# A change to a kernel

A Trainium2 kernel in Tile for eight cores. Each change is traced through the code before it is run; then its result is given, and at the end why.

## The inputs

From the reference program:

~~~python
D_MODEL = 1024
BATCH = 1
SEQ = 1024
DEPTH = 1
N_MIXERS = 2
N_HGRN = (DEPTH + N_MIXERS - 1) // N_MIXERS
N_CONV = DEPTH // N_MIXERS
HGRN_EXPAND = 128
HGRN_HEADS = D_MODEL // HGRN_EXPAND
HGRN_DK = HGRN_EXPAND
HGRN_FDIM = HGRN_HEADS * HGRN_DK
HGRN_DV = D_MODEL // HGRN_HEADS
HGRN_CHUNK = 64
CONV_WIDTH = 31
FFN_CONV_WIDTH = 3
D_FF = 2816
N_MOD = 6
EPS = 1e-6
kernel_name = "hybrid_hgrn2_conformer_convffn_adaln"
_drawn_inputs = setup_float32
def setup_float32(seed: int = 0) -> dict:
    key = jax.random.key(0)
    ks = jax.random.split(key, 24)
    D, F = D_MODEL, D_FF
    nrm = lambda k, shape, s: jax.random.normal(k, shape, jnp.float32) * s
    return {
        "x": nrm(ks[0], (BATCH, SEQ, D), 1.0),
        "c": nrm(ks[1], (BATCH, D), 1.0),
        "ada_w": nrm(ks[2], (DEPTH, D, N_MOD * D), 0.5 * D ** -0.5),
        "ada_b": nrm(ks[3], (DEPTH, N_MOD * D), 0.02),
        "pre_mix_g": 1.0 + nrm(ks[4], (DEPTH, D), 0.02),
        "post_mix_g": 1.0 + nrm(ks[5], (DEPTH, D), 0.02),
        "pre_ffn_g": 1.0 + nrm(ks[6], (DEPTH, D), 0.02),
        "post_ffn_g": 1.0 + nrm(ks[7], (DEPTH, D), 0.02),
        "hgrn_w_in": nrm(ks[8], (N_HGRN, D, 2 * HGRN_FDIM + 2 * D), D ** -0.5),
        "hgrn_lb_logits": nrm(ks[9], (DEPTH + 1, HGRN_FDIM), 1.0),
        "hgrn_gnorm_g": 1.0 + nrm(ks[10], (N_HGRN, HGRN_DV), 0.02),
        "hgrn_w_out": nrm(ks[11], (N_HGRN, D, D), D ** -0.5),
        "conv_w_in": nrm(ks[12], (N_CONV, D, 2 * D), D ** -0.5),
        "conv_b_in": nrm(ks[13], (N_CONV, 2 * D), 0.02),
        "conv_dw_w": nrm(ks[14], (N_CONV, CONV_WIDTH, D), CONV_WIDTH ** -0.5),
        "conv_dw_b": nrm(ks[15], (N_CONV, D), 0.02),
        "conv_ln_g": 1.0 + nrm(ks[16], (N_CONV, D), 0.02),
        "conv_ln_b": nrm(ks[17], (N_CONV, D), 0.02),
        "conv_w_out": nrm(ks[18], (N_CONV, D, D), D ** -0.5),
        "conv_b_out": nrm(ks[19], (N_CONV, D), 0.02),
        "ffn_w_up": nrm(ks[20], (DEPTH, D, 2 * F), D ** -0.5),
        "ffn_dw_w": nrm(ks[21], (DEPTH, FFN_CONV_WIDTH, 2 * F), FFN_CONV_WIDTH ** -0.5),
        "ffn_dw_b": nrm(ks[22], (DEPTH, 2 * F), 0.02),
        "ffn_w_down": nrm(ks[23], (DEPTH, F, D), F ** -0.5),
    }
def setup_float32(seed=0):
    import zlib
    import numpy as np
    out = dict(_drawn_inputs(seed))
    spreads = {}
    factors = {'pre_mix_g': 7.453,
     'post_mix_g': 8.0,
     'pre_ffn_g': 20.739,
     'post_ffn_g': 34.09,
     'hgrn_gnorm_g': 8.0,
     'ffn_dw_b': 21.505}
    for name, (base, spread) in spreads.items():
        noise = np.random.default_rng([zlib.crc32(name.encode()), seed]).standard_normal(out[name].shape)
        drawn = base * np.exp(spread * noise) if base else spread * noise
        out[name] = __import__('jax').numpy.asarray(drawn.astype(out[name].dtype))
    for name, factor in factors.items():
        out[name] = (out[name] * factor).astype(out[name].dtype)
    return out
def setup_inputs():
    return {k: jnp.asarray(v).astype(jnp.bfloat16) for k, v in setup_float32(0).items()}
~~~

## The kernel

This version passes the check below.

~~~python
from concourse import mybir
import concourse.bass as bass
from concourse.libnrt import PhysicalAddress, get_dma_mask_from_physical
from concourse.replica_groups import logical_to_physical_core_id
dt = mybir.dt
BF, F32 = dt.bfloat16, dt.float32
ACT = mybir.ActivationFunctionType
ALU = mybir.AluOpType
EPS = 1e-6
GROUP = [list(range(8))]
def input_shard_spec():
    return {}
def bc(ap, axis, n):
    ap = ap.unsqueeze(axis)
    shape = list(ap.shape)
    shape[axis] = n
    return ap.to_broadcast(shape)
def kernel(tc, ins, outs):
    nc = tc.nc
    v, s, g, t, sp = nc.vector, nc.scalar, nc.gpsimd, nc.tensor, nc.sync
    x = ins["x"][0]
    ada = ins["ada_w"][0]
    w_in = ins["hgrn_w_in"][0]
    wu_d = ins["ffn_w_up"][0]
    wd_d = ins["ffn_w_down"][0]
    out = outs[0][0]
    act = s.activation
    pid = sp.partition_id()
    pid_v = v.partition_id()
    pid_s = s.partition_id()
    P = tc.sbuf_pool(name="P", bufs=1)
    p = P.__enter__()
    PS = tc.psum_pool(name="PS", bufs=1)
    ps = PS.__enter__()
    M = tc.sbuf_pool(name="M", bufs=1)
    m = M.__enter__()
    def pst(shape, dty, name, tag):
        return ps.tile(shape, dty, name=name, tag=tag, bufs={"pj": 3, "kv": 2}.get(tag, 1))
    def dep(inst, prev, cls):
        tc.add_manual_dep(inst.ins, prev.ins.name, mybir.DependencyInfo(cls, mybir.DependencyReason.DATA), reason="order")
        return inst
    def after(inst, prev):
        return dep(inst, prev, mybir.DependencyClass.NoSync)
    dma_chain = []
    def wload(dst, src, gate=None, depth=2):
        d = sp.dma_start(out=dst, in_=src)
        if gate is not None:
            dep(d, gate, mybir.DependencyClass.Sync)
        elif len(dma_chain) >= depth:
            dep(d, dma_chain[-depth], mybir.DependencyClass.Sync)
        if dma_chain:
            after(d, dma_chain[-1])
        dma_chain.append(d)
    NLE = "natural_log_exp_and_others"
    tab0 = s.preload_act_table_set(NLE)
    xr = m.tile([128, 1024], BF, name="xr")
    xh = m.tile([32, 1024], BF, name="xh")
    xn = m.tile([128, 1024], BF, name="xn")
    xnT = [m.tile([128, 8, 64], BF, name=f"xnT{i}") for i in range(2)]
    for h in range(2):
        sp.dma_start(out=xr[h * 64 : (h + 1) * 64, :], in_=x[bass.ds(pid * 64 + h * 512, 64), :])
    crow = p.tile([1, 128], BF, name="crow")
    sp.dma_start(out=crow[:], in_=ins["c"][0][bass.ds(pid * 128, 128)].unsqueeze(0))
    adaA = m.tile([128, 2048], BF, name="adaA")
    sp.dma_start(out=adaA[:], in_=ada[bass.ds(pid * 128, 128), 0:2048])
    adaB = m.tile([128, 4096], BF, name="adaB")
    w4 = [m.tile([128, 8, 128], BF, name=f"w4_{n}") for n in range(4)]
    def w4src(n):
        return w_in[:, bass.ds(pid * 128 + n * 1024, 128)].rearrange("(k p) c -> p k c", p=128)
    rowA = p.tile([112, 128], BF, name="rowA")
    rowB = p.tile([88, 128], BF, name="rowB")
    rowC = p.tile([59, 128], BF, name="rowC")
    dww = ins["ffn_dw_w"][0]
    def rows(dst, lo, src, eng):
        n = src.shape[0] // 128
        eng.dma_start(out=dst[lo : lo + n, :], in_=src.rearrange("(k p) -> k p", p=128))
    sp.dma_start(out=rowC[57:59, :], in_=ins["hgrn_lb_logits"][:, bass.ds(pid * 128, 128)])
    sp.dma_start(out=w4[1][:], in_=w4src(1))
    ident = p.tile([128, 128], BF, name="ident")
    v.memset(ident[:], 1.0)
    g.affine_select(out=ident[:], in_=ident[:], pattern=[[-1, 128]], compare_op=ALU.is_equal, fill=0.0, base=0, channel_multiplier=1)
    rows(rowC, 0, ins["ada_b"][0], g)
    rows(rowC, 48, ins["pre_mix_g"][0], g)
    rows(rowC, 56, ins["hgrn_gnorm_g"][0], g)
    g.dma_start(out=xh[:], in_=x.rearrange("(b t) d -> b t d", t=64)[:, 62:64, :])
    rows(rowA, 0, ins["post_mix_g"][0], g)
    rows(rowA, 8, ins["pre_ffn_g"][0], g)
    rows(rowA, 16, ins["post_ffn_g"][0], g)
    rows(rowA, 24, ins["ffn_dw_b"][0], g)
    rows(rowA, 68, dww[2], g)
    rows(rowB, 0, dww[0], g)
    rows(rowB, 44, dww[1], g)
    hT = [m.tile([128, 8, 8, 64], BF, name=f"hT{i}") for i in range(2)]
    def tl(name, dty=BF, shape=(128, 512)):
        return m.tile(list(shape), dty, name=name, bufs=2)
    epst = p.tile([128, 1], F32, name="epst")
    v.memset(epst[:], EPS)
    one1 = p.tile([1, 1], BF, name="one1")
    v.memset(one1[:], 1.0)
    ones = p.tile([128, 128], BF, name="ones")
    v.memset(ones[:], 1.0)
    mhalf = p.tile([128, 4], F32, name="mhalf")
    v.memset(mhalf[:], -0.5)
    hmask = p.tile([128, 16], BF, name="hmask")
    v.memset(hmask[:], 1.0)
    v.memset(hmask[:, 0:2], 0.0)
    MS = tc.manual_schedule(engines={mybir.EngineType.PE})
    MS.__enter__()
    cps = pst([128, 1], F32, "cps", "tp")
    t.matmul(cps[:], crow[:], one1[:], start=True, stop=True)
    cT = p.tile([128, 2], F32, name="cT")
    v.tensor_copy(cT[:, 0:1], cps[:])
    v.tensor_scalar(cT[:, 1:2], cps[:], -80.0, None, ALU.max)
    ce = p.tile([128, 1], F32, name="ce")
    after(act(ce[:], cT[:, 1:2], ACT.Exp, scale=-1.0), tab0)
    v.tensor_scalar(ce[:], ce[:], 1.0, None, ALU.add)
    v.reciprocal(ce[:], ce[:])
    cond = p.tile([128, 1], BF, name="cond")
    v.tensor_mul(cond[:], cT[:, 0:1], ce[:])
    def matvec(adat, nj, name, tag="tp", prev=None):
        mp = pst([128, nj], F32, name + "ps", tag)
        for j in range(nj):
            a = t.matmul(mp[:, j : j + 1], adat[:, j * 128 : (j + 1) * 128], cond[:], start=True, stop=True)
            if prev is not None and j == 0:
                after(a, prev)
        mine = p.tile([128, nj], F32, name=name)
        v.tensor_copy(mine[:], mp[:])
        return mine, p.tile([128, 8, nj], F32, name=name + "e")
    ssx = m.tile([128, 3], F32, name="ssx")
    jx = xn
    after(act(jx[:, 0:512], xr[:, 0:512], ACT.Square, accum_out=ssx[:, 0:1]), tab0)
    v.scalar_tensor_tensor(jx[:, 512:1024], xr[:, 512:1024], 1.0, xr[:, 512:1024], ALU.mult, ALU.mult, accum_out=ssx[:, 1:2])
    v.tensor_add(ssx[:, 2:3], ssx[:, 0:1], ssx[:, 1:2])
    act(ssx[:, 2:3], ssx[:, 2:3], ACT.Ln, bias=epst[:], scale=1.0 / 1024)
    act(ssx[:, 2:3], ssx[:, 2:3], ACT.Exp, scale=-0.5)
    v.tensor_scalar(xn[:], xr[:], ssx[:, 2:3], None, ALU.mult)
    xnp = [pst([128, 4, 128], BF, "xnp", "pj") for _ in range(2)]
    for k in range(4):
        t.transpose(xnp[0][:, k, :], xn[:, k * 128 : (k + 1) * 128], ident[:])
    m1, m1e = matvec(adaA, 16, "mod1")
    for k in range(4, 8):
        t.transpose(xnp[1][:, k - 4, :], xn[:, k * 128 : (k + 1) * 128], ident[:])
    v.tensor_copy(xnT[0][:, 0:4, :], xnp[0][:, :, 0:64])
    s.copy(xnT[0][:, 4:8, :], xnp[1][:, :, 0:64])
    v.tensor_copy(xnT[1][:, 0:4, :], xnp[0][:, :, 64:128])
    xnT1 = s.copy(xnT[1][:, 4:8, :], xnp[1][:, :, 64:128])
    def modsum(every, nj, off, name):
        mod = p.tile([128, nj], F32, name=name + "s")
        v.tensor_reduce(mod[:], every[:].rearrange("p r j -> p j r"), mybir.AxisListType.X, ALU.add)
        v.tensor_add(mod[:], mod[:], pC[:, off : off + nj])
        return mod
    def bcast(cc, dst, srct, sem):
        return cc.remote_dma_broadcast_einops(dst, srct, remote_sem=sem, repeat="R p f -> S p R f")
    hTf = [hT[i][:].rearrange("p r k t -> p r (k t)") for i in range(2)]
    with tc.collective(replica_groups=GROUP, shared_outs=[m1e[:], hT[0][:], hT[1][:]], sems=3, stream="ag") as cc:
        n0 = bcast(cc, m1e[:], m1[:], cc.sems[0])
        n1 = bcast(cc, hTf[0], xnT[0][:].rearrange("p k t -> p (k t)"), cc.sems[1])
        n2 = bcast(cc, hTf[1], xnT[1][:].rearrange("p k t -> p (k t)"), cc.sems[2])
        cc.wait_inc(cc.sems[0], n0, acquire=[m1e[:]])
        cc.wait_inc(cc.sems[1], n1, acquire=[hT[0][:]])
        cc.wait_inc(cc.sems[2], n2, acquire=[hT[1][:]])
    pC = p.tile([128, 59], F32, name="pC")
    tpc = pst([128, 59], BF, "tpc", "tp")
    t.transpose(tpc[:], rowC[:], ident[0:59, 0:59])
    v.tensor_copy(pC[:], tpc[:])
    xT = [p.tile([128, 8, 66], BF, name=f"xT{h}") for h in range(2)]
    xp = pst([128, 8, 128], BF, "xp", "op")
    for k in range(8):
        (t.transpose(xp[:, k, :], xr[:, k * 128 : (k + 1) * 128], ident[:]))
    for h in range(2):
        s.copy(xT[h][:, :, 2:66], xp[:, :, h * 64 : (h + 1) * 64])
    def warmup(n, tag="op"):
        warm = pst([128, 512], F32, "warm", tag)
        for i in range(n):
            t.matmul(warm[:], ones[:], warm_rhs[0], start=True, stop=True)
    warm_rhs = [xr[:, 0:512]]
    mod1 = modsum(m1e, 16, 0, "mod1")
    G1 = p.tile([128, 8], F32, name="G1")
    v.scalar_tensor_tensor(G1[:], mod1[:, 8:16], 1.0, pC[:, 48:56], ALU.add, ALU.mult)
    sh1 = p.tile([128, 8], BF, name="sh1")
    v.tensor_copy(sh1[:], mod1[:, 0:8])
    pbias = [p.tile([128, 1], F32, name=f"pbias{n}") for n in range(4)]
    def prep_br(n):
        br = pst([128, 1], F32, "br", ("tp", "tp", "ao", "kv")[n])
        for k in range(8):
            t.matmul(br[:], w4[n][:, k, :], sh1[:, k : k + 1], start=(k == 0), stop=(k == 7))
        T["br", n] = br
    def prep_w(n):
        if n != 1:
            return g.tensor_mul(w4[n][:], w4[n][:], bc(G1[:], 2, 128))
        for k in range(8):
            last = v.tensor_scalar(w4[n][:, k, :], w4[n][:, k, :], G1[:, k : k + 1], None, ALU.mult)
        return last
    def prep_pb(n):
        v.tensor_copy(pbias[n][:], T["br", n][:])
    T = {}
    warmup(1, "ao")
    prep_br(1)
    warmup(2, "ao")
    gate = prep_w(1)
    prep_pb(1)
    wload(w4[2][:], w4src(2), gate=xnT1)
    wload(w4[0][:], w4src(0))
    wload(w4[3][:], w4src(3))
    wload(adaB[:], ada[bass.ds(pid * 128, 128), 2048:6144])
    wo = p.tile([128, 8, 1024], BF, name="wo", tag="wo")
    for k in range(0, 8, 2):
        wload(wo[:, k : k + 2, :], ins["hgrn_w_out"][0, k * 128 : (k + 2) * 128, :].rearrange("(k p) c -> p k c", p=128))
    wu0 = p.tile([128, 8, 2, 1408], BF, name="wu0")
    CG = [(0, 256), (256, 512), (512, 768), (768, 1024), (1024, 1408)]
    def load_wu(w, base):
        for lo, hi in CG:
            for ab in range(2):
                c0_ = ab * 2816 + base
                wload(w[:, :, ab, lo:hi], wu_d[:, c0_ + lo : c0_ + hi].rearrange("(k p) c -> p k c", p=128))
    wu0_pieces = [(ab, lo, hi) for lo, hi in CG for ab in range(2)]
    def wu0_load(n0, n1, gate=None):
        for i, (ab, lo, hi) in enumerate(wu0_pieces[n0:n1]):
            wload(
                wu0[:, :, ab, lo:hi],
                wu_d[:, ab * 2816 + lo : ab * 2816 + hi].rearrange("(k p) c -> p k c", p=128),
                gate=gate if i == 0 else None,
            )
    wu0_load(0, 3)
    amask = m.tile([128, 128], BF, name="amask")
    smask = m.tile([128, 512], BF, name="smask")
    atm = [m.tile([128, 4, 128], BF, name=f"atm{h}") for h in range(2)]
    kis = [[m.tile([128, 8, 64], BF, name=f"ki{h}_{i}") for i in range(1, 4)] for h in range(2)]
    send = [m.tile([128, 8, 66], BF, name=f"send{h}") for h in range(2)]
    sel = p.tile([16, 8, 128], BF, name="sel")
    Brow = p.tile([128, 1024], F32, name="Brow")
    g.memset(amask[:], 1.0)
    g.affine_select(out=amask[:], in_=amask[:], pattern=[[1, 128]], compare_op=ALU.is_ge, fill=0.0, base=0, channel_multiplier=-1)
    g.affine_select(out=amask[:, 64:128], in_=amask[:, 64:128], pattern=[[0, 64]], compare_op=ALU.is_ge, fill=0.0, base=-64, channel_multiplier=1)
    g.memset(smask[:], 1.0)
    g.memset(smask[:].rearrange("p (c l) -> p c l", l=64)[:, :, 0:1], 0.0)
    for h in range(2):
        g.memset(atm[h][:], 0.0)
        for i in range(2):
            g.memset(kis[h][i][:], 0.0)
    g.memset(send[0][:, 0, 0:2], 0.0)
    g.memset(sel[:], 1.0)
    g.affine_select(out=sel[:], in_=sel[:], pattern=[[-2, 8], [0, 128]], compare_op=ALU.is_ge, fill=0.0, base=0, channel_multiplier=1)
    g.affine_select(out=sel[:], in_=sel[:], pattern=[[2, 8], [0, 128]], compare_op=ALU.is_ge, fill=0.0, base=1, channel_multiplier=-1)
    lb = p.tile([128, 4], F32, name="lb")
    after(v.tensor_sub(lb[:, 0:1], pC[:, 58:59], pC[:, 57:58]), gate)
    v.tensor_scalar(lb[:, 0:1], lb[:, 0:1], 80.0, None, ALU.min)
    lastexp = act(lb[:, 0:1], lb[:, 0:1], ACT.Exp)
    v.tensor_scalar(lb[:, 0:1], lb[:, 0:1], 1.0, None, ALU.add)
    v.reciprocal(lb[:, 0:1], lb[:, 0:1])
    v.tensor_scalar(lb[:, 0:1], lb[:, 0:1], 4.54e-5, None, ALU.max)
    v.tensor_scalar(lb[:, 1:2], lb[:, 0:1], -1.0, 1.0, ALU.mult, ALU.add)
    v.memset(lb[:, 2:3], 1.0)
    lbc, omlb, onef = lb[:, 0:1], lb[:, 1:2], lb[:, 2:3]
    gn = p.tile([128, 1], F32, name="gn")
    v.tensor_copy(gn[:], pC[:, 56:57])
    vt = m.tile([128, 8, 128], BF, name="vt")
    S32 = []
    S16 = [m.tile([128, 4, 128], BF, name=f"S16_{i}", bufs=1) for i in range(4)]
    def proj_k(pp, n, h, k0):
        for k in range(k0, k0 + 4):
            t.matmul(pp[:], w4[n][:, k, :], hT[h][:, :, k, :], start=(k == 0), stop=(k == 7))
    def proj(n, h):
        pp = pst([128, 512], F32, "pj", "pj")
        proj_k(pp, n, h, 0)
        proj_k(pp, n, h, 4)
        return pp
    def vproj(h):
        pv = proj(2, h)
        vT = tl("qe")
        s.copy(vT[:], pv[:])
        return vT
    def vtrans(h, vT):
        vp = pst([128, 4, 128], BF, "vp", "tp")
        for b in range(4):
            t.transpose(vp[:, b, :], vT[:, b * 128 : (b + 1) * 128], ident[:])
        v.tensor_copy(vt[:, 4 * h : 4 * h + 4, :], vp[:])
    pf = [pst([128, 512], F32, "pj", "pj") for h in range(2)]
    xhp = pst([128, 8, 32], BF, "xhp", "op")
    for k in range(8):
        (t.transpose(xhp[:, k, :], xh[:, k * 128 : (k + 1) * 128], ident[0:32, 0:32]))
    xhs = p.tile([128, 8, 34], BF, name="xhs")
    v.memset(xhs[:, :, 0:2], 0.0)
    after(v.tensor_copy(xhs[:, :, 2:34], xhp[:]), gate)
    for h in range(2):
        (v.tensor_copy(xT[h][:, :, 0:2], xhs[:, :, bass.ds(pid_v * 2 + 16 * h, 2)]))
    hm = p.tile([128, 2], BF, name="hm")
    v.tensor_copy(hm[:], hmask[:, bass.ds(pid_v * 2, 2)])
    pA = p.tile([128, 112], F32, name="pA")
    pB = p.tile([128, 88], F32, name="pB")
    for src, dst, n in ((rowA, pA, 112), (rowB, pB, 88)):
        tp = pst([128, 112], BF, "rps", "kv")
        (t.transpose(tp[:, 0:n], src[:], ident[0:n, 0:n]))
        after(v.tensor_copy(dst[:], tp[:, 0:n]), gate)
    warmup(4, "ao")
    for h in range(2):
        proj_k(pf[h], 1, h, 0)
        proj_k(pf[h], 1, h, 4)
    offs = {1: 0, 2: 2, 3: 5}
    oR = [p.tile([128, 8, 66], BF, name=f"oR{h}") for h in range(2)]
    S32 = []
    def clamp(h):
        T["z", h] = tl("th", F32)
        v.tensor_scalar(T["z", h][:], pf[h][:], pbias[1][:], -80.0, ALU.add, ALU.max)
        act(T["z", h][:], T["z", h][:], ACT.Exp, scale=-1.0)
    def lnab(h):
        T["lb", h] = m.tile([128, 512], F32, name="lB", bufs=1)
        act(T["lb", h][:], T["z", h][:], ACT.Ln, bias=onef)
        if h:
            return
        T["lf", h] = tl("lf", F32)
        act(T["lf", h][:], T["z", h][:], ACT.Ln, scale=lbc, bias=onef)
    def rbf(h):
        T["rb", h] = m.tile([128, 512], F32, name="rb", bufs=1)
        act(T["rb", h][:], T["lb", h][:], ACT.Exp, scale=-1.0)
    def lfsub(h):
        v.tensor_sub(T["lf", h][:], T["lf", h][:], T["lb", h][:])
    def lnf(h):
        T["lf", h] = tl("lf", F32)
        act(T["lf", h][:], T["kk", h][:], ACT.Ln, scale=-1.0, bias=onef)
    def kk(h):
        T["kk", h] = m.tile([128, 512], F32, name=f"kk{h}", bufs=1) if h else m.tile([128, 512], BF, name=f"kk{h}", bufs=1)
        v.scalar_tensor_tensor(T["kk", h][:], T["z", h][:], omlb, T["rb", h][:], ALU.mult, ALU.mult)
    def scan(h):
        T["b", h] = m.tile([128, 512], F32, name="bcum", bufs=3)
        v.tensor_tensor_scan(T["b", h][:], smask[:], T["lf", h][:], 0.0, ALU.mult, ALU.add)
    def esub(h):
        b16 = T["b", h][:].rearrange("p (c l) -> p c l", l=16)
        T["e", h] = tl("lf", F32)
        v.tensor_sub(T["e", h][:].rearrange("p (c l) -> p c l", l=16), b16, bc(b16[:, :, 7], 2, 16))
    def xfac(h):
        b4 = T["b", h][:].rearrange("p (c j l) -> p c j l", j=4, l=16)
        r = b4[:, :, :, 7]
        X = tl("X", F32, (128, 8, 18))
        for i in (1, 2, 3):
            v.tensor_sub(X[:, :, offs[i] : offs[i] + i + 1], bc(r[:, :, i], 2, i + 1), r[:, :, 0 : i + 1])
        v.tensor_copy(X[:, :, 9:13], r)
        v.tensor_sub(X[:, :, 13:17], bc(b4[:, :, 3, 15], 2, 4), r)
        v.tensor_copy(X[:, :, 17], b4[:, :, 3, 15])
        T["X", h] = X
    def exps(h):
        T["ke", h], T["E", h], T["qe", h] = tl("ke"), tl("E", F32, (128, 8, 18)), tl("qe")
        act(T["ke", h][:], T["e", h][:], ACT.Exp, scale=-1.0)
        act(T["E", h][:], T["X", h][:], ACT.Exp)
        act(T["qe", h][:], T["e", h][:], ACT.Exp)
    def silu(src, name, h):
        T[name, h] = tl(name)
        act(T[name, h][:], src[:], ACT.Silu, bias=pbias[0 if name == "qs" else 3][:])
    def v4(ap):
        return ap.rearrange("p (c j l) -> p c j l", j=4, l=16)
    def ktm(h):
        T["kt", h] = tl("kt")
        v.tensor_mul(T["kt", h][:], T["kk", h][:], T["ke", h][:])
    def kendm(h):
        T["kend", h] = tl("kend")
        v.tensor_mul(v4(T["kend", h][:]), v4(T["kt", h][:]), bc(T["E", h][:, :, 13:17], 3, 16))
    def qtm(h):
        T["qt", h] = tl("qt")
        v.tensor_mul(T["qt", h][:], T["qs", h][:], T["qe", h][:])
    def qim(h):
        T["qi", h] = tl("qi")
        g.tensor_mul(v4(T["qi", h][:]), v4(T["qt", h][:]), bc(T["E", h][:, :, 9:13], 3, 16))
    def kim(h, i, eng):
        eng.tensor_mul(
            kis[h][i - 1][:].rearrange("p c (j l) -> p c j l", l=16)[:, :, 0 : i + 1, :],
            v4(T["kt", h][:])[:, :, 0 : i + 1, :],
            bc(T["E", h][:, :, offs[i] : offs[i] + i + 1], 3, 16),
        )
    def vcopy(h, pv):
        T["vT", h] = tl("osq")
        act(T["vT", h][:], pv[:], ACT.Identity, bias=pbias[2][:])
    def vtr(h):
        vp = pst([128, 4, 128], BF, "vp", "op")
        for b in range(4):
            t.transpose(vp[:, b, :], T["vT", h][:, b * 128 : (b + 1) * 128], ident[:])
        v.tensor_copy(vt[:, 4 * h : 4 * h + 4, :], vp[:])
    def kptr(h, eng=None):
        kp = pst([128, 4, 128], BF, "kp", "tp")
        for b in range(4):
            t.transpose(kp[:, b, :], T["kend", h][:, b * 128 : (b + 1) * 128], ident[:])
        T["keT", h] = tl("keT", BF, (128, 4, 128))
        (s.copy if eng is None else eng.tensor_copy)(T["keT", h][:], kp[:])
    def kvmm(h):
        T["kv", h] = []
        for half in range(2):
            kv = pst([128, 4, 128], F32, "kv", "kv")
            rows_ = slice(half * 64, half * 64 + 64)
            for b in range(4):
                t.matmul(kv[:, b, :], T["keT", h][rows_, b, :], vt[rows_, 4 * h + b, :], start=True, stop=True)
            T["kv", h].append(kv)
    def chain(h, q4):
        gi = 2 * h + q4
        S32.append(m.tile([128, 4, 128], F32, name="bcum", bufs=3))
        for c in range(4):
            cc_ = 4 * q4 + c
            kvc = T["kv", h][cc_ % 2][:, cc_ // 2, :]
            cur = S32[gi][:, c, :]
            if gi == 0 and c == 0:
                v.tensor_copy(cur, kvc)
            else:
                prev = S32[gi][:, c - 1, :] if c else S32[gi - 1][:, 3, :]
                v.scalar_tensor_tensor(cur, prev, T["E", h][:, cc_, 17:18], kvc, ALU.mult, ALU.add)
    def s16(h, q4):
        s.copy(S16[2 * h + q4][:], S32[2 * h + q4][:])
    def atmm(h):
        at = pst([128, 4, 2, 4, 16], F32, "at", "ao")
        qt5 = T["qt", h][:].rearrange("p (m c j l) -> p m c j l", c=2, j=4, l=16)
        for i in (0, 3, 2, 1):
            for b in range(4):
                lhs = T["kt", h][:, b * 128 : (b + 1) * 128] if i == 0 else kis[h][i - 1][:, 2 * b : 2 * b + 2, :].rearrange("p c l -> p (c l)")
                t.matmul(at[:, b, :, i, :], lhs, qt5[:, b, :, i, :], start=True, stop=True)
        T["at", h] = at
    def atcopy(h):
        v.copy_predicated(
            atm[h][:],
            bc(amask[:].bitcast(dt.uint16), 1, 4),
            T["at", h][:].rearrange("p m c j l -> p m (c j l)"),
        )
    def opmm(h):
        op = pst([128, 512], F32, "op", "op")
        T["op", h] = op
        for b in range(4):
            for half in range(2):
                c = 8 * h + 2 * b + half
                o_ = op[:, b * 128 + half * 64 : b * 128 + half * 64 + 64]
                t.matmul(o_, vt[:, 4 * h + b, :], atm[h][:, b, half * 64 : half * 64 + 64], start=True, stop=(c == 0))
                if c:
                    t.matmul(o_, S16[(c - 1) // 4][:, (c - 1) % 4, :], T["qi", h][:, (2 * b + half) * 64 : (2 * b + half) * 64 + 64], start=False, stop=True)
        T["osq", h] = tl("osq")
        act(T["osq", h][:], op[:], ACT.Square)
    def ogm(h):
        T["og", h] = tl("th", F32)
        v.scalar_tensor_tensor(T["og", h][:], T["op", h][:], gn[:], T["gs", h][:], ALU.mult, ALU.mult)
    def ssomm(h):
        T["sso", h] = pst([128, 4], F32, "sso", "tp")
        for b in range(4):
            t.matmul(T["sso", h][:, b : b + 1], T["osq", h][:, b * 128 : (b + 1) * 128], ones[:, 0:1], start=True, stop=True)
    def rsom(h):
        T["rsb", h] = rstd(T["sso", h], 128, 4, 1.0 / 128, "rso")
    def rsobc(h):
        T["rso", h] = pst([128, 512], F32, "rsq", "tp")
        for b in range(4):
            t.matmul(T["rso", h][:, b * 128 : (b + 1) * 128], bc(T["rsb", h][:, b], 1, 128), ident[:], start=True, stop=True)
    def sendm(h):
        v.tensor_mul(
            send[h][:, :, 2:66],
            T["og", h][:].rearrange("p (b l) -> p b l", l=64),
            T["rso", h][:].rearrange("p (b l) -> p b l", l=64),
        )
        T["sent", h] = v.tensor_copy(send[h][:, 1:8, 0:2], send[h][:, 0:7, 64:66])
        if h == 1:
            v.tensor_copy(send[1][:, 0, 0:2], send[0][:, 7, 64:66])
    def projh(n, h, part, pp=None):
        if part == 0:
            pp = pst([128, 512], F32, "pj", "pj")
        proj_k(pp, n, h, 4 * part)
        return pp
    def tab():
        s.preload_act_table_set(NLE)
    x1j = p.tile([128, 8, 2, 64], BF, name="x1j")
    h2 = [p.tile([128, 8, 66], BF, name=f"h2_{h}") for h in range(2)]
    def pt(name):
        return p.tile([128, 8, 66], BF, name=name, bufs=2)
    def colsum(sq, name):
        n = 66
        sp_ = pst([n, 1], F32, name + "p", "tp")
        for k in range(8):
            t.matmul(sp_[:], sq[:, k, :], ones[:, 0:1], start=(k == 0), stop=(k == 7))
        return rstd(sp_, n, 1, 1.0 / 1024, name)
    def rstd(sp_, n, w, scale, name):
        rs = p.tile([n, w], F32, name=name, bufs=2)
        v.tensor_scalar(rs[:], sp_[:], scale, EPS, ALU.mult, ALU.add)
        rsb = p.tile([n, w], BF, name=name + "b", bufs=2)
        g.tensor_tensor(rsb[:], rs[:], mhalf[0:n, 0:w], ALU.pow)
        return rsb
    def colbc(rsb, name):
        rp = pst([128, 66], F32, name + "q", "tp")
        t.matmul(rp[:], bc(rsb[:, 0], 1, 128), ident[0:66, 0:66], start=True, stop=True)
        return rp
    def ymm_pe(h, q, yps=None):
        yp = pst([128, 4, 66], F32, "yp", "pj")
        for i in range(4):
            mm = 4 * q + i
            for hh in range(8):
                t.matmul(yp[:, i, :], wo[:, hh, mm * 128 : (mm + 1) * 128], oR[h][:, hh, :], start=(hh == 0), stop=(hh == 7))
        if q:
            yps.append(yp)
        else:
            return pt("ysq"), pt("u"), [yp]
    def ysqm(ysq, yps, q):
        act(ysq[:, 4 * q : 4 * q + 4, :], yps[q][:], ACT.Square)
    def um(u, yps, q):
        v.tensor_mul(u[:, 4 * q : 4 * q + 4, :], yps[q][:], bc(A1[:, 4 * q : 4 * q + 4], 2, 66))
    def post_a(h, rs1, u):
        x1, xsq, xa = post_a1(h, rs1, u)
        post_a2(x1, xsq, xa)
        post_a3(x1, xa)
        return x1, xa, xsq
    def post_a1(h, rs1, u):
        x1, xsq, xa = pt("x1"), pt("xsq"), pt("ysq")
        v.tensor_mul(u[:], u[:], bc(rs1[:], 1, 8))
        v.tensor_add(x1[:], u[:], xT[h][:])
        return x1, xsq, xa
    def post_a2(x1, xsq, xa):
        act(xsq[:, 0:4, :], x1[:, 0:4, :], ACT.Square)
        v.tensor_mul(xsq[:, 4:8, :], x1[:, 4:8, :], x1[:, 4:8, :])
        v.tensor_mul(xa[:, 0:4], x1[:, 0:4], bc(A2[:, 0:4], 2, 66))
    def post_a3(x1, xa):
        g.tensor_mul(xa[:, 4:8], x1[:, 4:8], bc(A2[:, 4:8], 2, 66))
    def post_b(h, x1, xa, rs2):
        z = pt("u")
        v.tensor_mul(z[:], xa[:], bc(rs2[:], 1, 8))
        v.tensor_add(h2[h][:, 0:5, :], z[:, 0:5, :], bc(sh2[:, 0:5], 2, 66))
        g.tensor_add(h2[h][:, 5:8, :], z[:, 5:8, :], bc(sh2[:, 5:8], 2, 66))
        if h == 0:
            v.tensor_mul(h2[0][:, :, 0:2], h2[0][:, :, 0:2], bc(hm[:], 1, 8))
        g.tensor_copy(x1j[:, :, h, :], x1[:, :, 2:66])
    NS = 4
    gt = p.tile([128, 22, 2, 64], BF, name="gt")
    nup = [0]
    pend = []
    def flush():
        while pend:
            i, hs, cv = pend.pop(0)
            nh = len(hs)
            sa = p.tile([128, nh, 64], F32, name=f"sa{nh}", bufs=3)
            act(sa[:], cv[:, 0], ACT.Silu)
            g.tensor_mul(gt[:, i, hs[0] : hs[0] + nh, :], sa[:], cv[:, 1])
    def ffn_mm(i, hs):
        w, ii = (wu0, i) if i < 11 else (T["wu1"], i - 11)
        tag = ("pj", "pj", "pj", "op", "ao")[nup[0] % 5]
        nup[0] += 1
        nh = len(hs)
        up = pst([128, 2, nh, 66], F32, "up", tag)
        for ab in range(2):
            for j, h in enumerate(hs):
                for k in range(8):
                    t.matmul(up[:, ab, j, :], w[:, k, ab, ii * 128 : (ii + 1) * 128], h2[h][:, k, :], start=(k == 0), stop=(k == 7))
        return i, hs, up
    def ffn_ev(i, hs, up, mid=lambda: None):
        nh = len(hs)
        cv = p.tile([128, 2, nh, 64], F32, name=f"cv{nh}", bufs=4)
        for ab in range(2):
            ch = i + 22 * ab
            act(cv[:, ab], up[:, ab, :, 2:66], ACT.Identity, scale=pA[:, 68 + ch : 69 + ch], bias=pA[:, 24 + ch : 25 + ch])
        flush()
        for off, o in ((44, 1), (0, 0)):
            for ab in range(2):
                ch = i + 22 * ab
                if o == 0 and ab == 0:
                    mid()
                T["stt"] = v.scalar_tensor_tensor(cv[:, ab], up[:, ab, :, o : o + 64], pB[:, off + ch : off + ch + 1], cv[:, ab], ALU.mult, ALU.add)
        pend.append((i, hs, cv))
    def up_any(i, hs):
        ffn_ev(*ffn_mm(i, hs))
    def brow_t():
        hp = pst([16, 128], BF, "hp", "tp")
        t.transpose(hp[:], hl[:].rearrange("p k s -> p (k s)"), ident[:])
        return hp
    def brow(hp):
        hlT = p.tile([16, 128], BF, name="hlT")
        s.copy(hlT[:], hp[:])
        return hlT
    def brow2(hlT, hh):
        bp = pst([128, 4, 128], F32, "bp", "tp")
        for q in range(4):
            t.matmul(bp[:, q, :], sel[:, hh * 4 + q, :], hlT[:], start=True, stop=True)
        s.copy(Brow[:, hh * 512 : (hh + 1) * 512], bp[:].rearrange("p q c -> p (q c)"))
    MS2 = tc.manual_schedule(engines={mybir.EngineType.DVE, mybir.EngineType.Activation, mybir.EngineType.Pool})
    MS2.__enter__()
    clamp(0)
    lnab(0)
    rbf(0)
    clamp(1)
    lfsub(0)
    scan(0)
    lnab(1)
    prep_br(2)
    prep_w(2)
    warmup(3, "op")
    prep_br(0)
    warmup(4, "op")
    prep_w(0)
    esub(0)
    prep_pb(2)
    prep_pb(0)
    xfac(0)
    kk(0)
    v0 = projh(2, 0, 0)
    prep_br(3)
    prep_w(3)
    projh(2, 0, 1, v0)
    rbf(1)
    exps(0)
    vcopy(0, v0)
    ktm(0)
    kk(1)
    kendm(0)
    lnf(1)
    kptr(0)
    vtr(0)
    kim(0, 3, g)
    kim(0, 2, g)
    kim(0, 1, g)
    scan(1)
    kvmm(0)
    esub(1)
    q0 = proj(0, 0)
    xfac(1)
    prep_pb(3)
    chain(0, 0)
    exps(1)
    s.preload_act_table_set("silu_and_others")
    m2, m2e = matvec(adaB, 32, "mod2", "tp")
    with tc.collective(replica_groups=GROUP, shared_outs=[m2e[:]], sems=1, stream="mod2") as cc:
        n0 = bcast(cc, m2e[:], m2[:], cc.sems[0])
        cc.wait_inc(cc.sems[0], n0, acquire=[m2e[:]])
    v1 = proj(2, 1)
    silu(q0, "qs", 0)
    vcopy(1, v1)
    s16(0, 0)
    chain(0, 1)
    s16(0, 1)
    warm_rhs[0] = wo[:, 0, 0:512]
    qtm(0)
    qim(0)
    g0 = proj(3, 0)
    ktm(1)
    kendm(1)
    kptr(1)
    vtr(1)
    atmm(0)
    q1 = proj(0, 1)
    atcopy(0)
    silu(g0, "gs", 0)
    kvmm(1)
    opmm(0)
    kim(1, 3, g)
    kim(1, 2, g)
    kim(1, 1, g)
    silu(q1, "qs", 1)
    ssomm(0)
    chain(1, 0)
    rsom(0)
    ogm(0)
    g1 = proj(3, 1)
    rsobc(0)
    qtm(1)
    qim(1)
    silu(g1, "gs", 1)
    sendm(0)
    with tc.collective(replica_groups=GROUP, shared_outs=[oR[0][:]], sems=1, stream="a2a0") as cc:
        n1 = cc.remote_dma_broadcast_einops(oR[0][:], send[0][:], remote_sem=cc.sems[0], rearrange="R p S f -> S p R f")
        cc.wait_inc(cc.sems[0], n1, acquire=[oR[0][:]])
    wu0_load(3, 5, T["sent", 0])
    chain(1, 1)
    atmm(1)
    s16(1, 0)
    s16(1, 1)
    atcopy(1)
    opmm(1)
    ssomm(1)
    rsom(1)
    ogm(1)
    warmup(3, "ao")
    rsobc(1)
    sendm(1)
    with tc.collective(replica_groups=GROUP, shared_outs=[oR[1][:]], sems=1, stream="a2a1") as cc:
        n1 = cc.remote_dma_broadcast_einops(oR[1][:], send[1][:], remote_sem=cc.sems[0], rearrange="R p S f -> S p R f")
        cc.wait_inc(cc.sems[0], n1, acquire=[oR[1][:]])
    wu0_load(5, 10, T["sent", 1])
    mod2 = modsum(m2e, 32, 16, "mod2")
    A1 = p.tile([128, 8], F32, name="A1")
    v.tensor_mul(A1[:], mod2[:, 0:8], pA[:, 0:8])
    A2 = p.tile([128, 8], F32, name="A2")
    v.scalar_tensor_tensor(A2[:], mod2[:, 16:24], 1.0, pA[:, 8:16], ALU.add, ALU.mult)
    sh2 = mod2[:, 8:16]
    A3 = p.tile([128, 8], F32, name="A3")
    v.tensor_mul(A3[:], mod2[:, 24:32], pA[:, 16:24])
    hl = p.tile([128, 8, 2], BF, name="hl")
    v.tensor_copy(hl[:, :, 0], A3[:])
    v.tensor_sub(hl[:, :, 1], A3[:], hl[:, :, 0])
    warmup(4, "ao")
    ysq0, u0, yps0 = ymm_pe(0, 0)
    ysqm(ysq0, yps0, 0)
    ymm_pe(0, 1, yps0)
    um(u0, yps0, 0)
    ysqm(ysq0, yps0, 1)
    um(u0, yps0, 1)
    warmup(1, "ao")
    rs1b = colsum(ysq0, "rs1")
    warmup(1, "ao")
    ysq1, u1, yps1 = ymm_pe(1, 0)
    rs1q = colbc(rs1b, "rs1")
    x1, xsq, xa = post_a1(0, rs1q, u0)
    post_a2(x1, xsq, xa)
    ysqm(ysq1, yps1, 0)
    um(u1, yps1, 0)
    ymm_pe(1, 1, yps1)
    rs2b = colsum(xsq, "rs2")
    post_a3(x1, xa)
    ysqm(ysq1, yps1, 1)
    um(u1, yps1, 1)
    warmup(1, "kv")
    rs1b1 = colsum(ysq1, "rs1")
    rs2q = colbc(rs2b, "rs2")
    post_b(0, x1, xa, rs2q)
    warmup(2, "kv")
    rs1q = colbc(rs1b1, "rs1")
    M.__exit__(None, None, None)
    L = tc.sbuf_pool(name="L", bufs=1, reuse_waits="tile")
    l = L.__enter__()
    wu1 = T["wu1"] = l.tile([128, 8, 2, 1408], BF, name="wu1")
    wd = l.tile([128, 22, 1024], BF, name="wd")
    def load_wu1(j, gate=None):
        lo, hi = CG[j]
        for ab in range(2):
            c0_ = ab * 2816 + 1408
            wload(wu1[:, :, ab, lo:hi], wu_d[:, c0_ + lo : c0_ + hi].rearrange("(k p) c -> p k c", p=128), gate=gate if ab else None, depth=3 if j else 2)
    def load_wd(k0, k1):
        for k in range(k0, k1, 2):
            wload(wd[:, k : k + 2, :], wd_d[k * 128 : (k + 2) * 128, :].rearrange("(k p) c -> p k c", p=128), depth=3)
    every = p.tile([128, 4, 8, 256], BF, name="every", tag="wo")
    ss3 = l.tile([128, 2], F32, name="ss3")
    yb = l.tile([128, 2, 512], F32, name="yb")
    x1t = l.tile([128, 8, 128], BF, name="x1t")
    load_wu1(0)
    load_wd(0, 4)
    load_wu1(1)
    load_wd(4, 6)
    load_wu1(2)
    load_wd(6, 8)
    load_wu1(3)
    load_wd(8, 10)
    load_wu1(4)
    load_wd(10, 22)
    pa1 = post_a(1, rs1q, u1)
    m0 = ffn_mm(0, [0])
    rs2b1 = colsum(pa1[2], "rs2")
    m1 = ffn_mm(1, [0])
    ffn_ev(*m0)
    rs2q = colbc(rs2b1, "rs2")
    post_b(1, pa1[0], pa1[1], rs2q)
    m2_ = ffn_mm(2, [0])
    ffn_ev(*m1)
    ffn_ev(*m2_)
    for i in range(3, NS):
        up_any(i, [0])
    y2s = [pst([128, 512], F32, "y2", "kv") for n in range(2)]
    def down(f, n):
        t.matmul(y2s[n][:], gt[:, f].rearrange("p h t -> p (h t)"), wd[:, f, n * 512 : (n + 1) * 512], start=(f == 0), stop=(f == 21))
    order = list(range(22))
    nd = 0
    for i in range(22 - NS):
        if i < NS:
            up_any(i, [1])
        up_any(NS + i, [0, 1])
        if i == 4:
            hlT = brow(brow_t())
        if i in (6, 7):
            brow2(hlT, i - 6)
        if i == 9:
            xtp = pst([128, 8, 128], BF, "xtp", "tp")
            for q in range(8):
                t.transpose(xtp[:, q, :], x1j[:, q].rearrange("p h t -> p (h t)"), ident[:])
            s.copy(x1t[:], xtp[:])
        for _ in range(0 if i < 2 else 1):
            for n in range(2):
                down(order[nd], n)
            nd += 1
    flush()
    for n in range(2):
        for f in order[nd:]:
            down(f, n)
    for n in range(2):
        y2 = y2s[n]
        jk = l.tile([128, 512], BF, name="jk", bufs=1)
        act(jk[:], y2[:], ACT.Square, accum_out=ss3[:, n : n + 1])
        if n == 1:
            v.tensor_add(ss3[:, 0:1], ss3[:, 0:1], ss3[:, 1:2])
            v.tensor_scalar(ss3[:, 0:1], ss3[:, 0:1], 1.0 / 1024, EPS, ALU.mult, ALU.add)
            g.tensor_tensor(ss3[:, 0:1], ss3[:, 0:1], mhalf[:, 0:1], ALU.pow)
        v.tensor_mul(yb[:, n, :], y2[:], Brow[:, n * 512 : (n + 1) * 512])
    fin = l.tile([128, 4, 256], BF, name="fin")
    x1f = x1t[:].rearrange("p k c -> p (k c)")
    ybf = yb[:].rearrange("p k c -> p (k c)")
    with tc.collective(replica_groups=GROUP, shared_outs=[every[:]], sems=4, stream="fin") as cc:
        for n in range(4):
            c = slice(n * 256, (n + 1) * 256)
            v.scalar_tensor_tensor(fin[:, n, :], ybf[:, c], ss3[:, 0:1], x1f[:, c], ALU.mult, ALU.add)
        for arm in tc.SwitchCoreId([mybir.EngineType.Pool], n=128):
            rank = arm.logical % 8
            phys = [logical_to_physical_core_id(arm.logical - rank + r, arm.node_id_4) for r in range(8)]
            masks = [get_dma_mask_from_physical(phys[r], phys[0]) for r in range(8)]
            if rank:
                to = PhysicalAddress.from_phys(phys[0], node_id=arm.node_id_4)
                for n in range(4):
                    cc.remote_dma(every[:, n, rank, :], fin[:, n, :], remote_sem=cc.sems[n], pid=to.pnc, routing_id=to.rid, dma_engine_mask=masks[rank])
            else:
                cc.wait_entry_barrier(synchronizes=[every[:]])
                for n in range(4):
                    cc.wait_inc(cc.sems[n], sum(m_.bit_count() for m_ in masks[1:]), acquire=[every[:, n]])
    MS2.__exit__(None, None, None)
    MS.__exit__(None, None, None)
    for h in range(2):
        (sp if h == 0 else s).dma_start(
            cond=(pid if h == 0 else pid_s) == 0,
            out=out[h * 512 : h * 512 + 64, :].rearrange("t (n f) -> t n f", n=4),
            in_=fin[h * 64 : (h + 1) * 64],
        )
    for n in range(4):
        for h in range(2):
            (sp if h == 0 else s).dma_start(
                cond=(pid if h == 0 else pid_s) == 0,
                out=out[h * 512 + 64 : (h + 1) * 512, n * 256 : (n + 1) * 256].rearrange("(r t) f -> t r f", t=64),
                in_=every[h * 64 : (h + 1) * 64, n, 1:8],
            )
    L.__exit__(None, None, None)
    PS.__exit__(None, None, None)
    P.__exit__(None, None, None)
~~~

## The check

Each version is built for the chip and then run in the instruction-level simulator with its race detector on. The run must end, and the outputs must be finite and agree with the reference within bounds. A version can fail by a data race, a semaphore race, a deadlock, NaN or inf, wrong values, a read of memory that it has not written, or a refusal by the build. The simulator fills memory that was never written with NaN and refuses most reads of bytes that still belong to an earlier tile. Tile gives a tile its slot at its first write; tiles of one tag take their slots in the order in which the code first writes them, while other ready work may be reordered; a deadlock over slots is found when the kernel is built.

## Change 1, to the kernel above

~~~diff
--- before.py
+++ after.py
@@ -306,20 +306,15 @@
     def lnab(h):
         T["lb", h] = m.tile([128, 512], F32, name="lB", bufs=1)
         act(T["lb", h][:], T["z", h][:], ACT.Ln, bias=onef)
-        if h:
-            return
         T["lf", h] = tl("lf", F32)
         act(T["lf", h][:], T["z", h][:], ACT.Ln, scale=lbc, bias=onef)
     def rbf(h):
         T["rb", h] = m.tile([128, 512], F32, name="rb", bufs=1)
         act(T["rb", h][:], T["lb", h][:], ACT.Exp, scale=-1.0)
     def lfsub(h):
-        v.tensor_sub(T["lf", h][:], T["lf", h][:], T["lb", h][:])
-    def lnf(h):
-        T["lf", h] = tl("lf", F32)
-        act(T["lf", h][:], T["kk", h][:], ACT.Ln, scale=-1.0, bias=onef)
+        (g if h else v).tensor_sub(T["lf", h][:], T["lf", h][:], T["lb", h][:])
     def kk(h):
-        T["kk", h] = m.tile([128, 512], F32, name=f"kk{h}", bufs=1) if h else m.tile([128, 512], BF, name=f"kk{h}", bufs=1)
+        T["kk", h] = tl("kk")
         v.scalar_tensor_tensor(T["kk", h][:], T["z", h][:], omlb, T["rb", h][:], ALU.mult, ALU.mult)
     def scan(h):
         T["b", h] = m.tile([128, 512], F32, name="bcum", bufs=3)
@@ -581,6 +576,7 @@
     prep_br(0)
     warmup(4, "op")
     prep_w(0)
+    lfsub(1)
     esub(0)
     prep_pb(2)
     prep_pb(0)
@@ -590,27 +586,53 @@
     prep_br(3)
     prep_w(3)
     projh(2, 0, 1, v0)
-    rbf(1)
+    prep_pb(3)
     exps(0)
     vcopy(0, v0)
     ktm(0)
-    kk(1)
+    rbf(1)
     kendm(0)
-    lnf(1)
+    warmup(4, "op")
     kptr(0)
+    scan(1)
     vtr(0)
     kim(0, 3, g)
     kim(0, 2, g)
     kim(0, 1, g)
-    scan(1)
+    esub(1)
     kvmm(0)
-    esub(1)
     q0 = proj(0, 0)
     xfac(1)
-    prep_pb(3)
     chain(0, 0)
     exps(1)
     s.preload_act_table_set("silu_and_others")
+    chain(0, 1)
+    s16(0, 0)
+    v1 = proj(2, 1)
+    kk(1)
+    silu(q0, "qs", 0)
+    vcopy(1, v1)
+    s16(0, 1)
+    ktm(1)
+    qtm(0)
+    qim(0)
+    kendm(1)
+    g0 = projh(3, 0, 0)
+    atmm(0)
+    atcopy(0)
+    projh(3, 0, 1, g0)
+    silu(g0, "gs", 0)
+    kptr(1)
+    vtr(1)
+    kim(1, 3, g)
+    kim(1, 2, g)
+    kim(1, 1, g)
+    opmm(0)
+    kvmm(1)
+    warm_rhs[0] = wo[:, 0, 0:512]
+    q1 = proj(0, 1)
+    ssomm(0)
+    silu(q1, "qs", 1)
     m2, m2e = matvec(adaB, 32, "mod2", "tp")
     with tc.collective(replica_groups=GROUP, shared_outs=[m2e[:]], sems=1, stream="mod2") as cc:
         n0 = bcast(cc, m2e[:], m2[:], cc.sems[0])
@@ -639,10 +661,9 @@
     kim(1, 2, g)
     kim(1, 1, g)
     silu(q1, "qs", 1)
-    ssomm(0)
-    chain(1, 0)
     rsom(0)
     ogm(0)
+    chain(1, 0)
     g1 = proj(3, 1)
     rsobc(0)
     qtm(1)
@@ -652,23 +673,10 @@
     with tc.collective(replica_groups=GROUP, shared_outs=[oR[0][:]], sems=1, stream="a2a0") as cc:
         n1 = cc.remote_dma_broadcast_einops(oR[0][:], send[0][:], remote_sem=cc.sems[0], rearrange="R p S f -> S p R f")
         cc.wait_inc(cc.sems[0], n1, acquire=[oR[0][:]])
-    wu0_load(3, 5, T["sent", 0])
+    wu0_load(3, 6, T["sent", 0])
     chain(1, 1)
     atmm(1)
     s16(1, 0)
-    s16(1, 1)
-    atcopy(1)
-    opmm(1)
-    ssomm(1)
-    rsom(1)
-    ogm(1)
-    warmup(3, "ao")
-    rsobc(1)
-    sendm(1)
-    with tc.collective(replica_groups=GROUP, shared_outs=[oR[1][:]], sems=1, stream="a2a1") as cc:
-        n1 = cc.remote_dma_broadcast_einops(oR[1][:], send[1][:], remote_sem=cc.sems[0], rearrange="R p S f -> S p R f")
-        cc.wait_inc(cc.sems[0], n1, acquire=[oR[1][:]])
-    wu0_load(5, 10, T["sent", 1])
     mod2 = modsum(m2e, 32, 16, "mod2")
     A1 = p.tile([128, 8], F32, name="A1")
     v.tensor_mul(A1[:], mod2[:, 0:8], pA[:, 0:8])
@@ -680,8 +688,19 @@
     hl = p.tile([128, 8, 2], BF, name="hl")
     v.tensor_copy(hl[:, :, 0], A3[:])
     v.tensor_sub(hl[:, :, 1], A3[:], hl[:, :, 0])
-    warmup(4, "ao")
+    s16(1, 1)
+    atcopy(1)
+    opmm(1)
+    ssomm(1)
+    rsom(1)
+    ogm(1)
     ysq0, u0, yps0 = ymm_pe(0, 0)
+    rsobc(1)
+    sendm(1)
+    with tc.collective(replica_groups=GROUP, shared_outs=[oR[1][:]], sems=1, stream="a2a1") as cc:
+        n1 = cc.remote_dma_broadcast_einops(oR[1][:], send[1][:], remote_sem=cc.sems[0], rearrange="R p S f -> S p R f")
+        cc.wait_inc(cc.sems[0], n1, acquire=[oR[1][:]])
+    wu0_load(6, 10, T["sent", 1])
     ysqm(ysq0, yps0, 0)
     ymm_pe(0, 1, yps0)
     um(u0, yps0, 0)
~~~

### Trace

1. Hunks in order.
 - Helpers: `lnab(1)` now also writes `lf` 1; `lfsub(1)` moves to Pool; `lnf` goes; `kk` becomes a two-slot BF tag.
 - `lfsub(1)` is added before `esub(0)`.
 - The large hunk moves `prep_pb(3)`, `rbf(1)`, `scan(1)`, `esub(1)` and `kk(1)`, adds `warmup(4, "op")`, and inserts a block from `chain(0, 1)` to `silu(q1, "qs", 1)` ahead of `m2, m2e = matvec(...)`. PSUM tags: pj, tp, op, ao, kv.
 - Next hunk: removes the `ssomm(0)` that followed `silu(q1)`, and puts `chain(1, 0)` after `ogm(0)`.
 - Last hunks: the wu0 pieces become 3..6 and 6..10, and the half-1 tail (`s16(1, 1)` to the a2a1 send) moves below the `mod2` arithmetic and `ymm_pe(0, 0)`.

2. Half-1 gate path. `lf` has two slots. First writes are now lf0, lf1, e0, e1. e0 needs lf0 free; its last reader `scan(0)` precedes `esub(0)` on DVE. e1 needs a slot from lf1 or e0; `scan(1)` and `exps(0)` both precede `esub(1)`. `lB` has one slot: lB1 waits for `rbf(0)` and `lfsub(0)`, both written earlier. lf1 = Ln(1 + lb·z) − Ln(1 + z) is the same formula as half 0. The Pool operands are F32 SBUF tiles, which Pool may read. No fault in this path.

3. `kk(1)` after `rbf(1)`. `T["rb", 1]` is written by `rbf(1)` and read by `kk(1)`. The `rb` slot is free once `kk(0)` has run, and `kk(0)` stands earlier. z0 and z1 hold both `th` slots until their `kk`. `kk(1)` precedes `ktm(1)`, so the name exists. Closed by the order of the printed calls.

4. `prep_pb(3)` moved up. `br` 3 sits in tag kv, and `prep_br(3)` is issued before the pbias copy. The copy now precedes `kvmm(0)`, so both kv slots are available sooner. Fine.

5. Question: does the inserted block replace the old one after the mod2 collective? The large hunk covers old lines 590–616 and new 586–638, an offset of 22. The next hunk starts at old 639 and new 661, again 22. So old lines 617–638 are unchanged: `cc.wait_inc`, `v1 = proj(2, 1)`, `silu(q0, ...)`, `vcopy(1, v1)`, `s16(0, 0)`, `chain(0, 1)`, `s16(0, 1)`, and on through `kvmm(1)`, `opmm(0)`, `kim(1, 3, g)`. The whole sequence is therefore traced twice, once before and once after mod2. Call the copies #1 and #2.

6. Question: does `chain(0, 1)` twice spoil the S32 indices? After `chain(0, 0)` the list has 1 entry; #1 makes 2 and writes index 1; #2 makes 3 and writes index 1 again. `chain(1, 0)` appends a fourth and writes index 2, the tile created by #2. `chain(1, 1)` writes index 3, and index 4 is never written, so it takes no slot. The values are unchanged, since S32[1] is recomputed from S32[0] and the same kv. Indices are harmless.

7. Slots of tag kv, `bufs` 2. `kvmm(0)` runs once and fills both slots with `T["kv", 0]`. Readers are `chain(0, 0)`, `chain(0, 1)` #1 and now `chain(0, 1)` #2, which for `cc_` 4..7 reads `T["kv", h][cc_ % 2]`, hence both tiles. A tile's release depends on all its accessors, so neither slot is free before #2. `kvmm(1)` #1 is written before #2 and its first matmul needs a fresh kv slot. PE therefore stops at `kvmm(1)` #1 until DVE runs `chain(0, 1)` #2.

8. Can DVE get there? `MS` manually schedules PE, and `MS2` manually schedules DVE, Activation and Pool, so those engines keep the written order. The Trainium skill's PSUM page also calls the VectorE queue strict FIFO. Between them in DVE order stands matvec's `v.tensor_copy(mine[:], mp[:])` for mod2, which reads `mp`. Its 32 matmuls stand on PE after `kvmm(1)` #1, `proj(0, 1)` and `ssomm(0)`. Cycle: `kvmm(1)` #1 waits for `chain(0, 1)` #2, behind the m2 copy, which waits for matvec, behind `kvmm(1)` #1.

9. Tag tp, one slot, gives a second check. `ssomm(0)` now exists only before mod2 and allocates `sso` in tp. Its reader is `rsom(0)`, placed after the second `silu(q1, "qs", 1)`. `matvec(adaB, 32, "mod2", "tp")` needs tp at once. It waits for `rsom(0)`'s DVE `tensor_scalar`, which in DVE order follows the m2 copy, which needs matvec. This is a second cycle, independent of kv.

10. pj, three slots. q0 is held until `silu(q0)` #2, but the two other slots can serve v1, g0 and q1 of copy #1, whose evictions are all in that block. No verdict rests on pj.

11. Remaining hunks. wu0 pieces 3..6 and 6..10 still cover all ten. `T["sent", 1]` is set by `sendm(1)` before `wu0_load(6, 10, ...)`. `mod2` and `A1` are made before `um`. In the tail, `ymm_pe(0, 0)` takes pj while `rsobc(1)` uses tp after `ssomm(1)`'s `sso` has been read. No additional fault is visible there.

12. Weighing. The duplicated arithmetic would give the same values, so no wrong number is expected from it. The two slot cycles do not depend on timing: kv is met first on PE, then tp would stop the same stretch. A slot cycle is found when the kernel is built, before any simulated instruction. The forecast is a deadlock.

Verdict before the run: it deadlocks (chance of passing: 4 in 100).

### Result

The version deadlocked.

~~~text
concourse.bass_interp.DeadlockException: Deadlock detected!
Tile kv_637 (needed by I-638, InstMatmult from kernel.py::384) is waiting for a slot of tag 'kv' (without tag= or offset=, a tile's tag is its name) of pool 'PS' (bufs=2); all of that tag's slots are held by kv_506, kv_511.
If the tiles on a line above must be live at the same time, raise bufs= for their tag or give some of them another tag.
Core 0, ins I-639, InstMatmult from kernel.py::384 deadlocked waiting for instruction I-638, InstMatmult from kernel.py::384 to start in instruction I-639
Core 0, ins I-640, InstMatmult from kernel.py::384 deadlocked waiting for instruction I-638, InstMatmult from kernel.py::384 to start in instruction I-640
Core 0, ins I-644, InstMatmult from kernel.py::384 deadlocked waiting for instruction I-643, InstMatmult from kernels/tile_own_2
~~~

## Trying a fix

Steps 7 and 8 found it: kv_506 and kv_511 are the pair of `kvmm(0)`; kv_637, needed by I-638, is likely `kvmm(1)` #1. A repair must drop the copy after mod2 and also break step 9's tp cycle, by placing `rsom(0)` before `matvec`. The message's end is cut.

~~~diff
--- before.py
+++ after.py
@@ -634,33 +634,9 @@
     ssomm(0)
     silu(q1, "qs", 1)
+    rsom(0)
     m2, m2e = matvec(adaB, 32, "mod2", "tp")
     with tc.collective(replica_groups=GROUP, shared_outs=[m2e[:]], sems=1, stream="mod2") as cc:
         n0 = bcast(cc, m2e[:], m2[:], cc.sems[0])
         cc.wait_inc(cc.sems[0], n0, acquire=[m2e[:]])
-    v1 = proj(2, 1)
-    silu(q0, "qs", 0)
-    vcopy(1, v1)
-    s16(0, 0)
-    chain(0, 1)
-    s16(0, 1)
-    warm_rhs[0] = wo[:, 0, 0:512]
-    qtm(0)
-    qim(0)
-    g0 = proj(3, 0)
-    ktm(1)
-    kendm(1)
-    kptr(1)
-    vtr(1)
-    atmm(0)
-    q1 = proj(0, 1)
-    atcopy(0)
-    silu(g0, "gs", 0)
-    kvmm(1)
-    opmm(0)
-    kim(1, 3, g)
-    kim(1, 2, g)
-    kim(1, 1, g)
-    silu(q1, "qs", 1)
-    rsom(0)
     ogm(0)
     chain(1, 0)
~~~

With one copy left, `chain(0, 0)` and `chain(0, 1)` both stand before `kvmm(1)`, so both kv slots come free. `rsom(0)` reads `sso` before the m2 copy, so tp passes from `sso` to the mod2 product and then to `rsq`. `S32` again gets four entries, written at 0 to 3. The risk is a further ordering fault in the moved half-1 tail; recounting pj, op, ao and bcum shows none, so a pass is likely. Chance of passing: 88 in 100.

The patched version passed the check.

The patched version passed in the simulator; it was not run on a chip. The patch cures both slot cycles and keeps the change's new order. "by placing `rsom(0)` before `matvec`" names only one of the places: moving `ssomm(0)` below the mod2 block would serve too. Nor must it be the copy after mod2 that goes: dropping the one before it, with `kk(1)` kept ahead of `ktm(1)` and `ssomm(0)` kept below the mod2 block, would end both cycles as well, but would undo the change's new order. With the patch, `matvec` waits for `rsom(0)`'s read of `sso`. No run tested the removal of the copy or the move of `rsom(0)` by itself.

## Why change 1 failed

The rule, from the message and the code: a slot returns only after its tile's last accessor, and where no other slot of the tag can come free, that accessor may not stand, on a manually ordered engine, behind something that needs the instruction waiting for the slot. In the original kernel `chain(0, 1)` occurs once and before `kvmm(1)`, and `ssomm(0)` takes `tp` only after mod2's matvec, with `rsom(0)` soon behind it.

On a chip. The build stops while the instructions are being ordered, so no program exists and nothing reaches a chip.

The trace in hindsight. The forecast was right, by the right cause. Steps 7 and 8 decided it, and the message names that tag and its two holders.

Step 11 miscounts: "wu0 pieces 3..6 and 6..10 still cover all ten". They cover seven; `wu0_load(0, 3)` brings the other three. The conclusion holds.

Step 1 is too broad about the half-1 tail. All of it moves below the `mod2` arithmetic, but `s16(1, 1)` to `ogm(1)` stand before `ymm_pe(0, 0)`; only `rsobc(1)`, `sendm(1)` and the a2a1 send stand after it. The verdict does not rest on this.

Step 9's second cycle, over `tp`, follows from the code but is not in the printed part of the message, and no run met it by itself. The patched version lacks it, since `rsom(0)` now precedes matvec. No step rested on left-out lines.

To carry over. When a block is moved across another on manually ordered engines, use the hunk line offsets to see whether the old copy remains. Then, for each tag, check that the last accessor of a held tile does not stand, on its engine, behind something that needs the instruction waiting for the slot, unless another slot of the tag can come free.
